# A change to a kernel

A Trainium2 kernel in Tile. Each change is traced through the code before it is run; then its result is given, and at the end why.

## The inputs

From the reference program:

~~~python
D_MODEL = 1024
BATCH = 1
SEQ = 256
DEPTH = 2
N_META = 16
CHUNK = 128
PAD = CHUNK
ROPE_THETA = 10000.0
EPS = 1e-6
LB_FLOOR = 1e-30
RET_HEADS = 4
RET_DK = 128
RET_DV = 256
HG_HEADS = 8
HG_DK = 128
HG_DV = 128
DA_HEADS = 8
DA_DH = 64
DA_DV = 2 * DA_DH
N_BRANCH = 3
BRANCH_WIDTH = 1024
D_FF = 2816
CONV_W = 3
Q_BLOCK = 128
MASK_VALUE = -1e30
RET_QK_W = RET_HEADS * RET_DK
RET_V_W = RET_HEADS * RET_DV
HG_K_W = HG_HEADS * HG_DK
HG_V_W = HG_HEADS * HG_DV
DA_QK_W = DA_HEADS * 2 * DA_DH
DA_V_W = DA_HEADS * DA_DV
IN_SPLITS = (RET_QK_W, RET_QK_W, RET_V_W, RET_V_W, HG_K_W, HG_K_W, HG_V_W, HG_V_W, DA_QK_W, DA_QK_W, DA_V_W, N_BRANCH * D_MODEL)
IN_WIDTH = sum(IN_SPLITS)
F32 = jnp.float32
MLA_HEADS = 4
MLA_Q_RANK = 256
MLA_KV_RANK = 128
MLA_NOPE = 64
MLA_ROPE = 32
MLA_V = 64
CONV_WIDTH = 256
CONV_K = 3
DSA_HEADS = 4
DSA_HEAD_DIM = 64
IDX_HEADS = 8
IDX_DIM = 32
DSA_TOPK_MAX = 256
GLA_HEADS = 4
GLA_DK = 32
GLA_DV = 64
GLA_GATE_RANK = 16
GLA_TAU = 16.0
def setup_inputs(seed=0):
    out = dict(first_inputs(seed))
    for name, value in second_inputs(seed + 1).items():
        if name != "x":
            out[name + "_2"] = value
    return out
def setup_inputs(seed=0):
    import zlib
    import numpy as np
    out = dict(_drawn_inputs(seed))
    spreads = {}
    factors = {'mla_q_norm_g_2': 6.956, 'mla_kv_norm_g_2': 3.991, 'gla_b_gate_2': 2.868}
    for name, (base, spread) in spreads.items():
        noise = np.random.default_rng([zlib.crc32(name.encode()), seed]).standard_normal(out[name].shape)
        drawn = base * np.exp(spread * noise) if base else spread * noise
        out[name] = __import__('jax').numpy.asarray(drawn.astype(out[name].dtype))
    for name, factor in factors.items():
        out[name] = (out[name] * factor).astype(out[name].dtype)
    return out
~~~

## The kernel

This version passes the check below. Parts that the changes do not touch are left out, as marked.

~~~python
import math
from collections import deque
from contextlib import ExitStack
import numpy as np
import concourse.bass as bass
import concourse.tile as tile
from concourse import mybir
from concourse._compat import with_exitstack
F32 = mybir.dt.float32
F32R = mybir.dt.float32r
BF16 = mybir.dt.bfloat16
U8 = mybir.dt.uint8
# ... lines 13 to 16 left out
P = 128
D = 1024
KD = D // P
SEQ = 256
NM = 16
NT = NM + SEQ
# ... lines 23 to 27 left out
LB_FLOOR = 1e-30
# ... lines 29 to 41 left out
LEVELS = (64, 32, 16, 8, 4, 2, 1)
def shape_constants():
# ... lines 44 to 48 left out
    ident = np.eye(P, dtype=f)
    q = np.arange(P)
    caus = np.where(q[None, :] <= q[:, None], 0.0, NEG).astype(f)
    same = (q[:, None] // NM) == (q[None, :] // NM)
    metam = np.where(same & (q[None, :] <= q[:, None]), 0.0, NEG).astype(f)
    a = angles(64)
    r = np.arange(P)
    cda = np.cos(a).T[r % 32]
    sda = np.sin(a).T[r % 32] * np.where((r % 64) < 32, -1.0, 1.0)[:, None]
    a = angles(128)
    cre = np.cos(a).T[r % 64]
    sre = np.sin(a).T[r % 64] * np.where(r < 64, -1.0, 1.0)[:, None]
    inv2 = (f(THETA) ** (-np.arange(16, dtype=f) / f(16))).astype(f)[r % 16]
    sg2 = np.where((r % 32) < 16, -1.0, 1.0)
    even = ((r // NM) % 2 == 0).astype(f)
    cols = np.stack([inv2, sg2, even, 1.0 - even], axis=1)
    c1 = np.concatenate([ident, caus, metam, cda, sda, cre, sre, cols], axis=1).astype(f)
    masks = []
# ... lines 67 to 73 stand in the diff
    k = np.arange(P)
    qq = np.arange(SEQ)
    gap = qq[None, :] - k[:, None]
    d0 = np.where(gap[:, None, :] >= 0, np.exp(lg[None, :, None] * np.maximum(gap, 0)[:, None, :]), 0.0) * sc
    dm = np.zeros((P, 2, SEQ))
    dmm = np.zeros((P, 64))
    for h in range(4):
        for tk in range(NM):
            dm[NM * h + tk, h % 2] = np.exp(lg[h] * (NM + qq - tk)) * sc
            for tq in range(tk, NM):
                dmm[NM * h + tk, NM * h + tq] = np.exp(lg[h] * (tq - tk)) * sc
    rc = np.concatenate([d0.reshape(P, -1), dm.reshape(P, -1), dmm], axis=1).astype(f)
    return {"c1": c1, "lm": lm, "rc": rc}
class Stream:
# ... lines 88 to 94 left out
    def _dma(self):
# ... lines 96 to 98 left out
        nk, nf, srcs, fix = self.chunks[i]
# ... lines 100 to 107 left out
    def _split(self):
# ... lines 109 to 113 left out
        nk, nf = self.chunks[i][:2]
        raw = self.raws.pop(i)
        h = self.hl_pool.tile([P, nk, nf], F32R, name="wh", tag="wh")
        l = self.hl_pool.tile([P, nk, nf], F32R, name="wl", tag="wl")
        with self.tc.high_priority(HPS):
            self.nc.scalar.activation(h, raw, AF.Copy)
            self.nc.vector.tensor_tensor(l, raw, h.bitcast(F32), ALU.subtract)
        self.parts[i] = (h, l)
        self.n_split += 1
        while self.n_dma < min(len(self.chunks), i + 1 + self.raw_bufs):
            self._dma()
    def get(self):
        i = self.n_get
        while self.n_split <= min(i + self.ahead, len(self.chunks) - 1):
            self._split()
        self.n_get += 1
# ... lines 130 to 148 stand in the diff
    V, S, T, G = nc.vector, nc.scalar, nc.tensor, nc.gpsimd
    PSUM = bass.MemoryType.PSUM
    const = ctx.enter_context(tc.tile_pool(name="const", bufs=1))
    rawp = ctx.enter_context(tc.tile_pool(name="rawp", bufs=5))
    hlp = ctx.enter_context(tc.tile_pool(name="hlp", bufs=5))
    ps_lin = ctx.enter_context(tc.tile_pool(name="ps_lin", bufs=4, space=PSUM))
    ps_mx = ctx.enter_context(tc.tile_pool(name="ps_mx", bufs=4, space=PSUM))
    pools = {"n4": 23, "n1": 7}
    def tap(name, ap):
        if taps is not None and name in taps:
            nc.sync.dma_start(taps[name], ap)
    def t4(name, dt=F32, shape=(P, 4, NT)):
        return pools["act"].tile(list(shape), dt, name=name, tag="t4", bufs=pools["n4"])
    def t1(name, dt=F32, shape=(P, 512)):
        return pools["act"].tile(list(shape), dt, name=name, tag="t1", bufs=pools["n1"])
    def sm(name, shape, dt=F32):
        return pools["act"].tile(list(shape), dt, name=name, tag="sm", bufs=16)
    def one(name, shape, dt=F32):
        return pools["act"].tile(list(shape), dt, name=name, tag=name, bufs=1)
    def psm(name, shape):
        return ps_mx.tile(list(shape), F32, name=name, tag="mx")
    tt, ts, stt = V.tensor_tensor, V.tensor_scalar, V.scalar_tensor_tensor
    b1 = ExitStack()
    pools["act"] = b1.enter_context(tc.tile_pool(name="act1", bufs=1))
    c1 = const.tile([P, 3 * P + 4 * NT + 4], F32, name="c1")
    nc.sync.dma_start(c1, a["c1"])
    ident = c1[:, 0:P]
    o0 = 3 * P
# ... lines 177 to 184 stand in the diff
    V.tensor_copy(ident_b, ident)
    caus_b = const.tile([P, P], BF16, name="caus_b")
    V.tensor_copy(caus_b, c1[:, P:2 * P])
    metam_b = const.tile([P, P], BF16, name="metam_b")
    V.tensor_copy(metam_b, c1[:, 2 * P:3 * P])
    ones = const.tile([P, 3, P], F32, name="ones")
    V.memset(ones[:, 0], 1.0 / D)
    V.memset(ones[:, 1], 1.0 / P)
    V.memset(ones[:, 2], 1.0 / 256)
    eps = const.tile([P, 1], F32, name="eps")
    V.memset(eps, EPS)
    rmask = const.tile([P, 4, NT], F32, name="rmask")
    V.memset(rmask, 1.0)
    for t0 in (0, NM, NM + P):
# ... lines 199 to 231 left out
    def add_chunks(w, k0, nk, cols, step, fix=None):
# ... lines 233 to 243 left out
    def add_unit(key, kind, w, nk, cols, fix=None):
        nf = sum(wd for _, wd in cols)
        step = max(1, 1024 // nf)
        add_chunks(w, 0, nk, cols, step, fix)
        units.setdefault(key, []).append((kind, nk, nf, -(-nk // step)))
    def add_feats(key, w, nk, c0, nf, first_k=False):
# ... lines 250 to 257 left out
    for li in range(DEPTH):
# ... lines 259 to 288 left out
    def fix_qup(raw):
        src = raw[:, :, 256:384].rearrange("p k (h c) -> p k h c", c=32)
        dst = raw[:, :, 384:512].rearrange("p k (h c) -> p k h c", c=32)
# ... lines 292 to 294 left out
    for li in range(DEPTH):
# ... lines 296 to 324 left out
    bg = Background()
    def lin(key, xs, n, evac, nbg=1, c0=0):
        idx = 0
        for kind, nk, nf, nch in units[key]:
            nft = nf // P
            if kind == "k":
                pss = [ps_lin.tile([P, 512], F32, name="lin", tag="lin") for _ in range(nft)]
                k = 0
                for _ in range(nch):
                    h, l = st.get()
                    for kk in range(h.shape[1]):
                        xh, xl = xs(k)
                        for f in range(nft):
                            hf, lf = h[:, kk, f * P:(f + 1) * P], l[:, kk, f * P:(f + 1) * P]
                            T.matmul(pss[f][:, :n], hf, xh, start=(k == 0), stop=False)
                            T.matmul(pss[f][:, :n], lf, xh, start=False, stop=False)
                            T.matmul(pss[f][:, :n], hf, xl, start=False, stop=(k == nk - 1))
                        k += 1
                for f in range(nft):
# ... lines 344 to 350 stand in the diff
                    ps = ps_lin.tile([P, 512], F32, name="lin", tag="lin")
                    k = 0
                    for h, l in chs:
                        for kk in range(h.shape[1]):
                            xh, xl = xs(k)
                            hf, lf = h[:, kk, f * P:(f + 1) * P], l[:, kk, f * P:(f + 1) * P]
                            T.matmul(ps[:, :n], hf, xh, start=(k == 0), stop=False)
                            T.matmul(ps[:, :n], lf, xh, start=False, stop=False)
                            T.matmul(ps[:, :n], hf, xl, start=False, stop=(k == nk - 1))
                            k += 1
# ... lines 361 to 372 stand in the diff
        r = pool(name + "r", shape=shape)
        S.activation(u, ms, AF.Ln, bias=eps[:shape[0]])
        S.activation(r0, u, AF.Exp, scale=-0.5)
        stt(u, ms, EPS, r0, ALU.add, ALU.mult)
        stt(u, u, -0.5, r0, ALU.mult, ALU.mult)
        stt(r, u, 1.5, r0, ALU.add, ALU.mult)
        return r
    def split(h, l, x):
        S.activation(h, x, AF.Copy)
        tt(l, x, h.bitcast(F32), ALU.subtract)
# ... lines 383 to 393 left out
        def tile(self, j, x):
            self.x.append(x)
            gc = vcol(self.g, self.gi * KD + j)
            h, l = self.raw(j)
            S.activation(h, x, AF.Identity, scale=gc)
            stt(l, x, gc, h.bitcast(F32), ALU.mult, ALU.subtract)
            if j == 0:
                S.activation(self.acc, x, AF.Square)
            else:
                sq = t1("xsq", shape=(P, self.n))
                S.activation(sq, x, AF.Square)
                tt(self.acc, self.acc, sq, ALU.add)
            if j == KD - 1:
                ms = psm("xms", (P, self.n))
                T.matmul(ms, ones[:, 0], self.acc, start=True, stop=True)
                self.R = rsqrt(ms, (P, self.n), "xr", t1)
# ... lines 410 to 442 left out
    def v_natural(vT, name):
        res = t4(name, shape=(P, 2, 4, P))
        for i in range(2):
            pt = psm("pvt", (P, 4, P))
            for h in range(4):
                T.transpose(pt[:, h], vT[:, h, NM + i * P:NM + (i + 1) * P], ident)
            S.activation(res[:, i], pt, AF.Copy)
        return res
    def mixer1(li, xp):
        R = xp.R
        xp.normalize()
        S.preload_act_table_set(LNEXP)
        if li:
# ... lines 456 to 623 stand in the diff
                finish_pair(1, g, hp, po, ones[:, 1], sg=gt[:, 2 * hp:2 * hp + 2, NM:])
                yield
        def finish_pair(b, g, hp, po, on, sg=None, gcol=None):
            o = t1("fo", shape=(P, 2, SEQ))
            S.activation(o, po, AF.Copy)
# ... lines 629 to 633 left out
            if gcol is None:
                tt(o, o, sg, ALU.mult)
# ... lines 636 to 639 left out
            dl = BL[b][g][:, 2 * hp:2 * hp + 2, NM:]
            split(dh, dl, o)
        def finish_meta(b, po, on, sg=None, gcol=None):
            o = t1("fo", shape=(P, P))
            S.activation(o, po, AF.Copy)
            sq = t1("fsq", shape=(P, P))
            tt(sq, o, o, ALU.mult)
            ms = psm("fms", (P, P))
            T.matmul(ms, on, sq, start=True, stop=True)
            r = rsqrt(ms, (P, P), "fr")
            if gcol is None:
                tt(o, o, sg, ALU.mult)
                tt(o, o, r, ALU.mult)
            else:
                stt(o, o, gcol, r, ALU.mult, ALU.mult)
            ov = o.rearrange("p (h t) -> p h t", t=NM)
# ... lines 656 to 714 stand in the diff
        nc.sync.dma_start(lp, bass.AP(tensor=lsrc.tensor, offset=lsrc.offset + li * 256, ap=[[0, P], [64, 4], [1, 64]]))
        lpr = t1("lpr", shape=(P, 2, 64))
        tt(lpr, lp.rearrange("p (a b) c -> p a b c", b=2)[:, :, 0], lp.rearrange("p (a b) c -> p a b c", b=2)[:, :, 1], ALU.mult)
        lsum = sm("lsum", (P, 2))
        V.tensor_reduce(lsum, lpr, AX.X, ALU.add)
        S.activation(lsum, lsum, AF.Exp)
        nlam = one("nlam", [P, 2], F32)
        tt(nlam[:, 0:1], lsum[:, 1:2], lsum[:, 0:1], ALU.subtract)
        ts(nlam[:, 0:1], nlam[:, 0:1], -lam_init, None, ALU.add)
        ts(nlam[:, 1:2], vcol("sub", li), 1.0 - lam_init, None, ALU.mult)
        dm = {n: one(f"dm{n}", (P, 8, NM)) for n in ("q", "k")}
        dvst = one("dvst", [P, P], F32)
        def da(g, q, k, vT):
# ... lines 728 to 730 left out
            pt = psm("pvs", (P, P))
            vm = t1("vm", shape=(P, 4, NM))
# ... lines 733 to 737 left out
            for hp in range(2):
                w = t4("daw", shape=(P, 2, n0 + n1))
                for j in range(2):
# ... lines 741 to 744 left out
                    for m in range(2):
                        r0 = 64 * m
# ... lines 747 to 760 left out
                r0 = 64 * g + 32 * hp
# ... lines 762 to 785 left out
        def da_meta():
            p = t1("dmp", shape=(P, 2, P))
            nmx, sums = sm("nmx", (P, 2)), sm("dsum", (P, 2))
            for m in range(2):
                r0 = 64 * m
                ps = psm("dps", (P, P))
                T.matmul(ps, dm["q"][r0:r0 + 64].rearrange("p h t -> p (h t)"),
                         dm["k"][r0:r0 + 64].rearrange("p h t -> p (h t)"), start=True, stop=False)
                T.matmul(ps, ident_b, metam_b, start=False, stop=True)
                V.tensor_reduce(nmx[:, m:m + 1], ps, AX.X, ALU.max, negate=True)
                S.activation(p[:, m], ps, AF.Exp, bias=nmx[:, m:m + 1], accum_out=sums[:, m:m + 1])
            V.reciprocal(sums, sums)
            ts(sums[:, 1:2], sums[:, 1:2], nlam[:, 0:1], None, ALU.mult)
            w = t1("dmw", shape=(P, P))
            ts(w, p[:, 0], sums[:, 0:1], None, ALU.mult)
            stt(w, p[:, 1], sums[:, 1:2], w, ALU.mult, ALU.add)
            pw = psm("dpw", (P, P))
            T.transpose(pw, w, ident)
            wt = t1("dmwt", shape=(P, P))
            V.tensor_copy(wt, pw)
            po = psm("dmpo", (P, P))
            T.matmul(po, dvst, wt, start=True, stop=True)
            yield
            finish_meta(2, po, ones[:, 1], gcol=nlam[:, 1:2])
            yield
        for g in range(2):
            q, k, vT = (t4(f"d{n}") for n in ("q", "k", "v"))
            lin((li, "dk", g), xp.xs, NT, lambda i, ps: rope_tile(k[:, i], ps, cda, sda, 32, 1.0), 2)
# ... lines 814 to 821 stand in the diff
        rvst = one("rvst", [64, 2, P], F32)
        rsg = one("rsg", [P, 2, 4, NM], F32)
        def ret(g, vT, gt, rcd, rcm):
            vn = v_natural(vT, "rvn")
            vm = t1("vm", shape=(P, 2, 2, NM))
            V.tensor_copy(vm, vT.rearrange("p (a b) t -> p b a t", b=2)[:, :, :, 0:NM])
            for hf in range(2):
                pt = psm("pvs", (P, P))
                T.matmul(pt[32 * g:32 * g + 32], vm[:, hf].rearrange("p a t -> p (a t)"), ident, start=True, stop=True)
                V.tensor_copy(rvst[32 * g:32 * g + 32, hf], pt[32 * g:32 * g + 32])
            yield
            kmp = t1("rkmp", shape=(P, 2, 32))
# ... lines 834 to 837 left out
            r0 = 32 * g
            for j in range(2):
                T.matmul(pm[r0:r0 + 32, j], kmp[:, j], rq[:, 2 * g + j, NM:], start=True, stop=True)
            atm = t1("ratm", shape=(P, 2, SEQ))
            tt(atm[r0:r0 + 32], pm[r0:r0 + 32], rcm[r0:r0 + 32, 0:2 * SEQ].rearrange("p (a b) -> p a b", b=SEQ), ALU.mult)
            yield
            for j in range(2):
# ... lines 845 to 848 left out
                at = t1("rat", shape=(P, 3 * P))
# ... lines 850 to 869 left out
        def ret_meta(rcm):
            ps = psm("rps", (P, 64))
            km, qm = t1("rkm", shape=(P, 4, NM)), t1("rqm", shape=(P, 4, NM))
            V.tensor_copy(km, rk[:, :, 0:NM])
            V.tensor_copy(qm, rq[:, :, 0:NM])
            T.matmul(ps[0:64], km.rearrange("p h t -> p (h t)"), qm, start=True, stop=True)
            at = t1("rat", shape=(64, 64))
            tt(at, ps[0:64], rcm[0:64, 2 * SEQ:2 * SEQ + 64], ALU.mult)
            po = psm("rpo", (P, 2, 64))
            for hf in range(2):
                T.matmul(po[:, hf], rvst[:, hf], at, start=True, stop=True)
            o = t1("fo", shape=(P, 2, 64))
            S.activation(o, po, AF.Copy)
            sq = t1("fsq", shape=(P, 2, 64))
            tt(sq, o, o, ALU.mult)
            ms = psm("fms", (P, 64))
            T.matmul(ms, ones[:, 2], sq[:, 0], start=True, stop=False)
            T.matmul(ms, ones[:, 2], sq[:, 1], start=False, stop=True)
            r = rsqrt(ms, (P, 64), "fr")
            yield
            tt(o, o, rsg.rearrange("p b h t -> p b (h t)"), ALU.mult)
            tt(o, o, r[:, None, :].to_broadcast([P, 2, 64]), ALU.mult)
            for g in range(2):
                for hf in range(2):
                    ov = o[:, hf].rearrange("p (h t) -> p h t", t=NM)[:, 2 * g:2 * g + 2]
                    dh = BH[0][g].rearrange("p (a b) t -> p a b t", b=2)[:, :, hf, 0:NM]
                    dl = BL[0][g].rearrange("p (a b) t -> p a b t", b=2)[:, :, hf, 0:NM]
                    split(dh, dl, ov)
            yield
        rcd, rcm = t4("rcd", shape=(P, 4, SEQ)), t4("rcm", shape=(P, 2 * SEQ + 64))
        nc.sync.dma_start(rcd, a["rc"][:, 0:4 * SEQ].rearrange("p (h q) -> p h q", q=SEQ))
        nc.sync.dma_start(rcm, a["rc"][:, 4 * SEQ:])
        for g in range(2):
# ... lines 903 to 915 stand in the diff
            sig = [t4("mg0"), t4("mg1")]
            def ev_g(i, ps):
                S.activation(sig[i // 4][:, i % 4], ps, AF.Copy)
                if i == KD - 1:
                    sigmoid([(t, t) for t in sig])
# ... lines 921 to 928 stand in the diff
                tap(f"b{li}{b}h{i}", BH[b][i].bitcast(F32))
            def ev_b(i, ps):
                sg, yt = sig[i // 4][:, i % 4], y[i // 4][:, i % 4]
                if bi == 0:
                    tt(yt, ps, sg, ALU.mult)
                else:
                    tt(sg, ps, sg, ALU.mult)
                    tt(yt, yt, sg, ALU.add)
                if bi == 2:
                    split(yH[i // 4][:, i % 4], yL[i // 4][:, i % 4], yt)
            lin((li, "wb", b), lambda k: (BH[b][k // 4][:, k % 4], BL[b][k // 4][:, k % 4]), NT, ev_b, 3)
        xp2 = XPrep("nffn", li, NT)
# ... lines 941 to 949 left out
    for li in range(DEPTH):
        for part in range(2):
# ... lines 952 to 957 left out
            pt = psm("pcv", (P, 88))
            T.transpose(pt, rows, ident[0:88, 0:88])
            V.tensor_copy(cvw[:, li, 88 * part:88 * part + 88], pt)
    def ffn1(li, xp, nxt, last):
        R = xp.R
# ... lines 963 to 976 left out
        for j in range(KF // 2):
            gs = {}
            def ev(i, ps):
# ... lines 980 to 989 left out
        t0 = NM if last else 0
# ... lines 991 to 1000 left out
        def tile(self, j, x):
            if j == 0:
                S.activation(self.acc, x, AF.Square)
            else:
                sq = t1("xsq", shape=(P, self.n))
                S.activation(sq, x, AF.Square)
                tt(self.acc, self.acc, sq, ALU.add)
    for li in range(DEPTH):
# ... lines 1009 to 1027 left out
    R = rsqrt(ms, (P, SEQ), "xr")
# ... lines 1029 to 1057 left out
        S.activation(cos2, r, AF.Sin, scale=-1.0, bias=hpi)
# ... lines 1059 to 1070 left out
    for li in range(DEPTH):
# ... lines 1072 to 1077 left out
    def mixer2(li, xp):
        R = xp.R
# ... lines 1080 to 1083 left out
        def rows(dst, scale=1.0):
            def ev(i, ps):
# ... lines 1086 to 1139 left out
        def indexer():
# ... lines 1141 to 1147 left out
            for h in range(8):
                r0 = 32 * (h % 4)
# ... lines 1150 to 1163 left out
            for x, dst, n in ((s0, sel0, P), (s1, sel1, N2)):
# ... lines 1165 to 1174 left out
                V.tensor_copy(dst, x)
                yield
# ... lines 1177 to 1180 left out
        def ev_b(i, ps):
            if i == 0:
                tt(ckv, ps, R, ALU.mult)
            else:
                for q in range(2):
# ... lines 1186 to 1192 stand in the diff
        tt(sq, cq, cq, ALU.mult)
        ms = psm("mms", (P, N2))
        for j in range(2):
            T.matmul(ms, ones[:, 2], sq[:, j], start=(j == 0), stop=(j == 1))
        Rq = rsqrt(ms, (P, N2), "mq")
# ... lines 1198 to 1200 left out
        T.matmul(ms, ones[:, 1], sk, start=True, stop=True)
# ... lines 1202 to 1222 left out
        sg = w2("gsig")
# ... lines 1224 to 1236 left out
        def mla():
            pt = psm("mpv", (P, 2, 2, P))
            for j in range(2):
                for i in range(2):
                    T.transpose(pt[:, i, j], vT2[:, j, i * P:(i + 1) * P], ident)
            vn = t1("mvn", shape=(P, 2, 2 * P))
            S.activation(vn, pt.rearrange("p i j c -> p i (j c)"), AF.Copy)
            yield
            def scores(h):
# ... lines 1246 to 1252 stand in the diff
                T.matmul(pt[:, i], dvT[64:128, i * P:(i + 1) * P], ident[64:128, 64:128], start=True, stop=True)
            vn = t1("dvn2", shape=(P, 2, 64))
            S.activation(vn, pt, AF.Copy)
            yield
            def scores(h):
# ... lines 1258 to 1264 stand in the diff
            z, e = t1("gz", shape=(P, N2)), t1("ge", shape=(P, N2))
            ts(z, pz, vcol("gb", li), None, ALU.add)
            stt(e, z, -1.0, z, ALU.mult, ALU.min)
            S.activation(e, e, AF.Exp)
            S.activation(e, e, AF.Ln, bias=1.0)
            stt(z, z, 0.0, e, ALU.min, ALU.subtract)
            ts(z, z, 1.0 / 16, None, ALU.mult)
            cb = t1("gcb", shape=(P, N2))
            V.tensor_tensor_scan(cb, gmask, z, 0.0, ALU.mult, ALU.add)
            pt = psm("gpv", (P, 2, 2, P))
# ... lines 1275 to 1280 left out
            at = gat
            yield
            for n, s in enumerate((1, 2, 4, 8, 16, 32, 64)):
                qb, kb = qk2[n % 2]
                d = t1("gd", shape=(P, N2))
                def vw(x):
                    return x.rearrange("p (b c) -> p b c", c=2 * s)
                nb = N2 // (2 * s)
# ... lines 1289 to 1300 left out
            qb, kb = qk2[1]
# ... lines 1302 to 1313 left out
            for hp in range(2):
                po = psm("gpo", (P, N2))
                for j in range(2):
                    h = 2 * hp + j
                    T.matmul(po[64 * j:64 * j + 64], vn[:, 0, 64 * h:64 * h + 64], at[:, h, 0:2], start=True, stop=False)
                    T.matmul(po[64 * j:64 * j + 64, P:], vn[:, 1, 64 * h:64 * h + 64], at[:, h, 2], start=False, stop=True)
                pd = psm("gpd", (P, N2))
                T.matmul(pd, bones[:, hp], prod, start=True, stop=True)
                o = t1("go", shape=(P, N2))
                tt(o, pd, gv[:, hp], ALU.mult)
# ... lines 1324 to 1326 left out
                ms = psm("gms", (P, N2))
                T.matmul(ms, bo64, s_, start=True, stop=True)
                r = rsqrt(ms, (P, N2), "gr")
                stt(o, o, vcol("gn", li), r, ALU.mult, ALU.mult)
# ... lines 1331 to 1337 stand in the diff
        tt(cx, cx, cc, ALU.mult)
        def ev_cb(i, ps):
            y = t1("cy", shape=(P, N2))
            wc = [vcol("cw", 6 * li + 2 * j + i) for j in range(3)]
            u = cx[:, i]
            ts(y, u, wc[2], None, ALU.mult)
            stt(y[:, 1:], u[:, :N2 - 1], wc[1], y[:, 1:], ALU.mult, ALU.add)
            stt(y[:, 2:], u[:, :N2 - 2], wc[0], y[:, 2:], ALU.mult, ALU.add)
            tt(y, y, ps, ALU.mult)
            split(CH[1][:, i], CL[1][:, i], y)
        lin((li, "2cb"), xp.xs, N2, ev_cb, 2)
        y = [None, None]
        for bi, b in enumerate(BR2):
            sig = [w2("mg") for _ in range(4)]
            def ev_gate(i, ps):
                S.activation(half(sig, i), ps, AF.Copy)
                if i == KD - 1:
                    sigmoid([(t, t) for t in sig])
# ... lines 1356 to 1363 stand in the diff
            def ev_br(i, ps):
                sg, yt = half(sig, i), half(y, i)
                if bi == 0:
                    tt(yt, ps, sg, ALU.mult)
                else:
                    tt(sg, ps, sg, ALU.mult)
                    tt(yt, yt, sg, ALU.add)
# ... lines 1371 to 1382 left out
    qk2 = [[con2.tile([P, N2], F32, name=f"{n}c{i}") for n in "qk"] for i in range(2)]
    for pair in qk2:
# ... lines 1385 to 1389 left out
    for t0 in (0, P):
# ... lines 1391 to 1400 left out
        def tile(self, j, x):
            if j == 0:
                S.activation(self.acc, x, AF.Square)
            else:
                sq = t1("xsq", shape=(P, N2))
                S.activation(sq, x, AF.Square)
                tt(self.acc, self.acc, sq, ALU.add)
            xg = t1("xg", shape=(P, N2))
            S.activation(xg, x, AF.Identity, scale=vcol("afin", j))
            for i in range(2):
                T.transpose(self.po[i][j // 4][:, j % 4], xg[:, i * P:(i + 1) * P], ident)
# ... lines 1412 to 1424 left out
    def ffn2(li, xp, nxt):
        R = xp.R
# ... lines 1427 to 1429 left out
        for j in range(KF // 2):
            gs = {}
            def ev(i, ps):
# ... lines 1433 to 1452 left out
    for li in range(DEPTH):
# ... lines 1454 to 1481 left out
~~~

## The check

Each version is built for the chip and then run in the instruction-level simulator with its race detector on. The run must end, and the outputs must be finite and agree with the reference within bounds. A version can fail by a data race, a semaphore race, a deadlock, NaN or inf, wrong values, a read of memory that it has not written, or a refusal by the build. The simulator fills memory that was never written with NaN and refuses most reads of bytes that still belong to an earlier tile. Tile gives a tile its slot at its first write; tiles of one tag take their slots in the order in which the code first writes them, while other ready work may be reordered; a deadlock over slots is found when the kernel is built.

## Change 1, to the kernel above

~~~diff
--- before.py
+++ after.py
@@ -67,7 +67,6 @@
     for s in LEVELS:
         blk = (q[:, None] // (2 * s)) == (q[None, :] // (2 * s))
         masks.append(blk & ((q[:, None] % (2 * s)) < s) & ((q[None, :] % (2 * s)) >= s))
-    masks.append(masks[-1] | np.eye(P, dtype=bool))
     lm = np.stack(masks, axis=1).reshape(P, -1).astype(f)
     lg = np.log1p(-np.exp2(-5.0 - np.arange(4, dtype=np.float64)))
     sc = 128.0 ** -0.5
@@ -130,19 +129,36 @@
         return self.parts.pop(i)
 class Background:
     def __init__(self):
-        self.q = deque()
-    def add(self, g):
-        self.q.append(g)
-    def step(self, n=1):
-        while n > 0 and self.q:
+        self.lanes = [deque(), deque(), deque()]
+        self.turn = 0
+        self.credit = 0.0
+    def add(self, g, lane=0, key=None):
+        self.lanes[lane].append((key, g))
+    def _one(self, lane):
+        q = self.lanes[lane]
+        while q:
             try:
-                next(self.q[0])
-                n -= 1
+                next(q[0][1])
+                return True
             except StopIteration:
-                self.q.popleft()
-    def drain(self):
-        while self.q:
-            self.step(1)
+                q.popleft()
+        return False
+    def step(self, n):
+        self.credit += n
+        while self.credit >= 1:
+            self.credit -= 1
+            for _ in self.lanes:
+                self.turn = (self.turn + 1) % len(self.lanes)
+                if self._one(self.turn):
+                    break
+            else:
+                self.credit = 0.0
+    def need(self, *keys):
+        def left():
+            return [l for l, q in enumerate(self.lanes) if any(k in keys for k, _ in q)]
+        while left():
+            for l in left():
+                self._one(l)
 @with_exitstack
 def kernel_body(ctx: ExitStack, tc: tile.TileContext, a: dict, taps=None, stop=None):
     nc = tc.nc
@@ -177,8 +193,8 @@
     cda, sda = c1[:, o0:o0 + NT], c1[:, o0 + NT:o0 + 2 * NT]
     cre, sre = c1[:, o0 + 2 * NT:o0 + 3 * NT], c1[:, o0 + 3 * NT:o0 + 4 * NT]
     ccol = c1[:, o0 + 4 * NT:]
-    lmask = const.tile([P, len(LEVELS) + 1, P], U8, name="lmask")
-    lmf = t4("lmf", shape=(P, len(LEVELS) + 1, P))
+    lmask = const.tile([P, len(LEVELS), P], U8, name="lmask")
+    lmf = t4("lmf", shape=(P, len(LEVELS), P))
     nc.sync.dma_start(lmf, a["lm"].rearrange("p (m q) -> p m q", q=P))
     V.tensor_copy(lmask, lmf)
     ident_b = const.tile([P, P], BF16, name="ident_b")
@@ -344,7 +360,7 @@
                     with tc.high_priority(HPE):
                         evac(idx, pss[f][:, :n])
                     idx += 1
-                    bg.step(nbg)
+                    bg.step(nbg * nk / KD)
             else:
                 chs = [st.get() for _ in range(nch)]
                 for f in range(nft):
@@ -361,12 +377,14 @@
                     with tc.high_priority(HPE):
                         evac(idx, ps[:, :n])
                     idx += 1
-                    bg.step(nbg)
-    def sigmoid(pairs):
-        for o, i in pairs:
-            ins = S.activation(o, i, AF.Sigmoid)
+                    bg.step(nbg * nk / KD)
+    def act_batch(ops):
+        for o, i, fn in ops:
+            ins = S.activation(o, i, fn)
         with tc.issue_after(ins.ins), tc.high_priority(HP):
             S.preload_act_table_set(LNEXP)
+    def sigmoid(pairs):
+        act_batch([(o, i, AF.Sigmoid) for o, i in pairs])
     def rsqrt(ms, shape, name, pool=t1):
         u = pool(name + "u", shape=shape)
         r0 = pool(name + "r0", shape=shape)
@@ -456,168 +474,117 @@
             h0, h1 = vcol("lb", 0, 8), vcol("lb", 8, 8)
             m = sm("lbm", (P, 8))
             tt(m, h0, h1, ALU.max)
-            d0, d1 = sm("lbd0", (P, 8)), sm("lbd1", (P, 8))
-            tt(d0, h0, m, ALU.subtract)
-            tt(d1, h1, m, ALU.subtract)
-            e0, e1 = sm("lbe0", (P, 8)), sm("lbe1", (P, 8))
-            S.activation(e0, d0, AF.Exp)
-            S.activation(e1, d1, AF.Exp)
-            tt(e0, e0, e1, ALU.add)
-            S.activation(e1, e0, AF.Ln)
-            lbt = one("lbt", [P, 3, 8], F32)
-            tt(lbt[:, 0], d0, e1, ALU.subtract)
-            tt(lbt[:, 1], d1, e1, ALU.subtract)
-            ts(lbt[:, 1], lbt[:, 1], math.log(LB_FLOOR), None, ALU.max)
-            tt(lbt[:, 2], lbt[:, 0], lbt[:, 1], ALU.subtract)
+            lbt = one("lbt", [P, 2, 8], F32)
+            for i, h in enumerate((h0, h1)):
+                tt(lbt[:, i], h, m, ALU.subtract)
+            S.activation(lbt, lbt, AF.Exp)
+            tt(m, lbt[:, 0], lbt[:, 1], ALU.add)
+            V.reciprocal(m, m)
+            for i in range(2):
+                tt(lbt[:, i], lbt[:, i], m, ALU.mult)
+            ts(lbt[:, 1], lbt[:, 1], LB_FLOOR, None, ALU.max)
         BH = {b: [None, None] for b in range(3)}
         BL = {b: [None, None] for b in range(3)}
         def new_branch(b, g):
             BH[b][g] = t4(f"bh{b}{g}", F32R)
             BL[b][g] = t4(f"bl{b}{g}", F32R)
-        hm = {n: one(f"hm{n}", (P, 8, NM)) for n in ("q", "k", "cb", "sg")}
         hvst = one("hvst", [P, P], F32)
-        qk = [[t4(f"{n}b{i}", shape=(P, 4, SEQ)) for n in "qk"] for i in range(2)]
-        for pair in qk:
-            for t in pair:
-                G.memset(t, 0.0)
-        def hgrn(g, f, q, vT, gt):
+        hmat = one("hmat", [P, 64], F32)
+        hsg = one("hsg", [P, 8, NM], F32)
+        def hgrn(g, f, k, q, vT, gt):
             hs = range(4)
-            e = t4("he")
-            ls = t4("hls")
-            S.activation(e, f, AF.Abs)
-            S.activation(e, e, AF.Exp, scale=-1.0)
-            S.activation(e, e, AF.Ln, bias=1.0)
-            stt(ls, f, 0.0, e, ALU.min, ALU.subtract)
-            stt(f, f, 0.0, e, ALU.max, ALU.add)
-            yield
-            k = t4("hk")
-            if li == 0:
-                S.activation(k, f, AF.Exp, scale=-1.0)
-                ts(f, ls, -math.log(LB_FLOOR), None, ALU.add)
-                ts(ls, ls, math.log(LB_FLOOR), None, ALU.max)
-            else:
-                for h in hs:
-                    hh = 4 * g + h
-                    S.activation(k[:, h], f[:, h], AF.Exp, scale=-1.0, bias=lbt[:, 0, hh:hh + 1])
-                for h in hs:
-                    hh = 4 * g + h
-                    ts(f[:, h], ls[:, h], lbt[:, 2, hh:hh + 1], None, ALU.add)
-                    ts(ls[:, h], ls[:, h], lbt[:, 0, hh:hh + 1], lbt[:, 1, hh:hh + 1], ALU.add, ALU.max)
-            yield
-            S.activation(e, f, AF.Abs)
-            S.activation(e, e, AF.Exp, scale=-1.0)
-            S.activation(e, e, AF.Ln, bias=1.0)
-            lf = f
-            tt(lf, ls, e, ALU.add)
-            cbt = t4("hcb")
-            V.tensor_tensor_scan(cbt.rearrange("p h t -> p (h t)"), rmask.rearrange("p h t -> p (h t)"),
-                                 lf.rearrange("p h t -> p (h t)"), 0.0, ALU.mult, ALU.add)
-            cb = cbt[:, :, NM:]
-            yield
-            V.tensor_copy(hm["cb"][:, 4 * g:4 * g + 4], cbt[:, :, 0:NM])
-            V.tensor_copy(hm["q"][:, 4 * g:4 * g + 4], q[:, :, 0:NM])
-            V.tensor_copy(hm["k"][:, 4 * g:4 * g + 4], k[:, :, 0:NM])
-            tap(f"lf{li}{g}", lf)
-            tap(f"k{li}{g}", k)
+            m0 = 64 * g
+            qf = t4("hqf")
+            tt(qf, q, f, ALU.mult)
+            at0 = t4("hat0", shape=(P, 4, SEQ))
+            at1 = t1("hat1", shape=(P, 4, P))
+            eb, ebt, o = {1: f}, t4("heb"), 0
+            for s in (2, 4, 8, 16, 32, 64, 128):
+                nb = (NT if s <= NM else SEQ) // s
+                eb[s] = ebt.rearrange("p h t -> p (h t)")[:, o:o + 4 * nb].rearrange("p (h b) -> p h b", h=4)
+                o += 4 * nb
+            def level(qx, mask):
+                km = t1("hkm", shape=(P, 4, NM))
+                S.activation(km, k[:, :, 0:NM], AF.Copy)
+                for i, dst in ((0, at0[:, :, 0:P]), (1, at1)):
+                    ps = psm("hps", (P, 4, P))
+                    sl = slice(NM + i * P, NM + i * P + P)
+                    for h in hs:
+                        T.matmul(ps[:, h], k[:, h, sl], qx[:, h, sl], start=True, stop=True)
+                    mask(dst, ps, lambda m: m[:, None, :].to_broadcast([P, 4, P]))
+                ps = psm("hps", (P, 64))
+                T.matmul(ps[m0:m0 + 64], km.rearrange("p h t -> p (h t)"), qx[:, :, 0:NM], start=True, stop=True)
+                mask(hmat[m0:m0 + 64], ps[m0:m0 + 64], lambda m: m[m0:m0 + 64, m0:m0 + 64])
+            def update(s):
+                o = 0 if s < NM else NM
+                e = eb[s][:, :, 1:] if s == NM else eb[s]
+                ev = e.rearrange("p h (b c) -> p h b c", c=2)
+                nb = (NT - o) // (2 * s)
+                for x, a0, c in ((k, 0, 1), (qf, s, 0)):
+                    xv = x[:, :, o:].rearrange("p h (b c) -> p h b c", c=2 * s)[:, :, :, a0:a0 + s]
+                    tt(xv, xv, ev[:, :, :, c:c + 1].to_broadcast([P, 4, nb, s]), ALU.mult)
+                tt(eb[2 * s], ev[:, :, :, 0], ev[:, :, :, 1], ALU.mult)
+            level(q, lambda dst, ps, at: tt(dst, ps, at(ident), ALU.mult))
+            yield
             vn = v_natural(vT, "hv")
-            pt = psm("pvs", (P, P))
             vm = t1("vm", shape=(P, 4, NM))
             V.tensor_copy(vm, vT[:, :, 0:NM])
-            T.matmul(pt[64 * g:64 * g + 64], vm.rearrange("p h t -> p (h t)"), ident, start=True, stop=True)
-            V.tensor_copy(hvst[64 * g:64 * g + 64], pt[64 * g:64 * g + 64])
-            yield
-            at0 = t4("hat0", shape=(P, 4, SEQ))
-            at1 = t1("hat1", shape=(P, 4, P))
-            G.memset(at0, 0.0)
-            G.memset(at1, 0.0)
-            qx, kx = q[:, :, NM:], k[:, :, NM:]
-            qb, kb = qk[0]
-            def pv2(t, s):
-                return t.rearrange("p h (b c) -> p h b c", c=2 * s)
-            eo = t4("heo", shape=(P, 2, 4, P))
-            lfo = pv2(lf[:, :, NM:], 1)[:, :, :, 1]
-            S.activation(eo[:, 0], lfo, AF.Exp)
-            S.activation(eo[:, 1], lfo, AF.Exp, scale=-1.0)
-            tt(pv2(qb, 1)[:, :, :, 1], pv2(qx, 1)[:, :, :, 1], eo[:, 0], ALU.mult)
-            tt(pv2(kb, 1)[:, :, :, 1], pv2(kx, 1)[:, :, :, 1], eo[:, 1], ALU.mult)
-            S.activation(pv2(qb, 1)[:, :, :, 0], pv2(qx, 1)[:, :, :, 0], AF.Copy)
-            S.activation(pv2(kb, 1)[:, :, :, 0], pv2(kx, 1)[:, :, :, 0], AF.Copy)
-            def small_level(qb, kb, mi):
-                for i, dst in ((0, at0[:, :, 0:P]), (1, at1)):
-                    ps = psm("hps", (P, 4, P))
-                    for h in hs:
-                        T.matmul(ps[:, h], kb[:, h, i * P:(i + 1) * P], qb[:, h, i * P:(i + 1) * P], start=True, stop=True)
-                    V.copy_predicated(dst, lmask[:, mi][:, None, :].to_broadcast([P, 4, P]), ps)
-            small_level(qb, kb, len(LEVELS))
-            yield
-            def level(s, bufs, kdst=None):
-                qb, kb = bufs
-                if kdst is None:
-                    kdst = pv2(kb, s)[:, :, :, 0:s]
-                dl = t4("hdl", shape=(P, 4, SEQ))
-                cv, d4 = pv2(cb, s), pv2(dl, s)
-                nb = SEQ // (2 * s)
-                tt(d4, cv, cv[:, :, :, s - 1:s].to_broadcast([P, 4, nb, 2 * s]), ALU.subtract)
-                S.activation(d4[:, :, :, 0:s], d4[:, :, :, 0:s], AF.Exp, scale=-1.0)
-                S.activation(d4[:, :, :, s:], d4[:, :, :, s:], AF.Exp)
-                tt(kdst, pv2(kx, s)[:, :, :, 0:s], d4[:, :, :, 0:s], ALU.mult)
-                tt(pv2(qb, s)[:, :, :, s:], pv2(qx, s)[:, :, :, s:], d4[:, :, :, s:], ALU.mult)
-            nb_i = 1
-            for s in (2, 4, 8, 16):
-                level(s, qk[nb_i % 2])
-                small_level(*qk[nb_i % 2], LEVELS.index(s))
-                nb_i += 1
+            pt = psm("pvs", (P, P))
+            T.matmul(pt[m0:m0 + 64], vm.rearrange("p h t -> p (h t)"), ident, start=True, stop=True)
+            V.tensor_copy(hvst[m0:m0 + 64], pt[m0:m0 + 64])
+            yield
+            for s in (1, 2, 4, 8):
+                level(qf, lambda dst, ps, at: V.copy_predicated(dst, at(lmask[:, LEVELS.index(s)]), ps))
                 yield
+                update(s)
+                yield
+            s = NM
+            for i, dst in ((0, at0[:, :, 0:P]), (1, at1)):
+                ps = psm("hps", (P, 4, P))
+                sl = slice(NM + i * P, NM + i * P + P)
+                for h in hs:
+                    T.matmul(ps[:, h], k[:, h, sl], qf[:, h, sl], start=True, stop=True)
+                V.copy_predicated(dst, lmask[:, LEVELS.index(s)][:, None, :].to_broadcast([P, 4, P]), ps)
+            kmp = t1("hkmp", shape=(P, 4, 32))
+            G.memset(kmp, 0.0)
+            for par in range(2):
+                V.tensor_copy(kmp.rearrange("p (a b) c -> p a b c", b=2)[:, :, par, NM * par:NM * par + NM],
+                              k[:, :, 0:NM].rearrange("p (a b) c -> p a b c", b=2)[:, :, par])
+            yield
+            update(s)
+            yield
             for s in (32, 64):
-                qb, kb = qk[nb_i % 2]
-                nb_i += 1
-                level(s, (qb, kb), kb[:, :, 0:P].rearrange("p h (b c) -> p h b c", c=s))
-                ps = psm("hps", (P, 4, P))
-                for h in hs:
-                    qv = qb[:, h].rearrange("p (b c) -> p b c", c=2 * s)[:, :, s:]
-                    T.matmul(ps[:, h], kb[:, h, 0:P], qv, start=True, stop=True)
-                for b in range(P // s):
-                    i, o = divmod(b * 2 * s, P)
-                    dst = at0 if i == 0 else at1
-                    S.activation(dst[o:o + s, :, o + s:o + 2 * s], ps[b * s:(b + 1) * s, :, b * s:(b + 1) * s], AF.Copy)
+                ps = psm("hps", (P, 2, 4, s))
+                for i in range(2):
+                    for o in range(0, P, 2 * s):
+                        t0 = NM + i * P + o
+                        for h in hs:
+                            T.matmul(ps[o:o + s, i, h], k[:, h, t0:t0 + s], qf[:, h, t0 + s:t0 + 2 * s], start=True, stop=True)
+                for i, dst in ((0, at0), (1, at1)):
+                    for o in range(0, P, 2 * s):
+                        S.activation(dst[o:o + s, :, o + s:o + 2 * s], ps[o:o + s, i], AF.Copy)
                 yield
-            qb, kb = qk[nb_i % 2]
-            for h in hs:
-                S.activation(kb[:, h, 0:P], cb[:, h, 0:P], AF.Exp, scale=-1.0, bias=cb[:, h, P - 1:P])
-            S.activation(qb, cb, AF.Exp)
-            tt(kb[:, :, 0:P], kb[:, :, 0:P], kx[:, :, 0:P], ALU.mult)
-            tt(qb, qb, qx, ALU.mult)
+                update(s)
+                yield
             ps = psm("hps", (P, 4, P))
             for h in hs:
-                T.matmul(ps[:, h], kb[:, h, 0:P], qb[:, h, P:], start=True, stop=True)
+                T.matmul(ps[:, h], k[:, h, NM:NM + P], qf[:, h, NM + P:], start=True, stop=True)
             S.activation(at0[:, :, P:], ps, AF.Copy)
             yield
-            ee = sm("hee", (P, 4))
-            S.activation(ee, cb[:, :, P - 1], AF.Exp)
-            for h in hs:
-                ts(qb[:, h, P:], qb[:, h, P:], ee[:, h:h + 1], None, ALU.mult)
-            kmp = t1("hkmp", shape=(P, 4, 32))
-            V.memset(kmp, 0.0)
-            cbm = hm["cb"][:, 4 * g:4 * g + 4]
-            km = t1("hkm", shape=(P, 4, NM))
-            tt(km, cbm, cbm[:, :, NM - 1:NM].to_broadcast([P, 4, NM]), ALU.subtract)
-            S.activation(km, km, AF.Exp, scale=-1.0)
-            for par in range(2):
-                tt(kmp.rearrange("p (a b) c -> p a b c", b=2)[:, :, par, NM * par:NM * par + NM],
-                   km.rearrange("p (a b) c -> p a b c", b=2)[:, :, par],
-                   hm["k"][:, 4 * g:4 * g + 4].rearrange("p (a b) c -> p a b c", b=2)[:, :, par], ALU.mult)
+            tt(qf[:, :, NM + P:], qf[:, :, NM + P:], eb[128][:, :, 0:1].to_broadcast([P, 4, P]), ALU.mult)
+            yield
             atm = t1("hatm", shape=(P, 2, SEQ))
             ps = psm("hpsm", (P, 2, SEQ))
             for h in hs:
-                r0 = 64 * g + 32 * (h // 2)
-                T.matmul(ps[r0:r0 + 32, h % 2], kmp[:, h], qb[:, h], start=True, stop=True)
-            S.activation(atm[64 * g:64 * g + 64], ps[64 * g:64 * g + 64], AF.Copy)
+                r0 = m0 + 32 * (h // 2)
+                T.matmul(ps[r0:r0 + 32, h % 2], kmp[:, h], qf[:, h, NM:], start=True, stop=True)
+            S.activation(atm[m0:m0 + 64], ps[m0:m0 + 64], AF.Copy)
             yield
             for hp in range(2):
                 po = psm("hpo", (P, 2, SEQ))
                 for j in range(2):
                     h = 2 * hp + j
-                    r0 = 64 * g + 32 * hp
+                    r0 = m0 + 32 * hp
                     T.matmul(po[:, j], vn[:, 0, h], at0[:, h], start=True, stop=False)
                     T.matmul(po[:, j, P:], vn[:, 1, h], at1[:, h], start=False, stop=False)
                     T.matmul(po[:, j], hvst[r0:r0 + 32], atm[r0:r0 + 32, j], start=False, stop=True)
@@ -656,59 +623,43 @@
             for g in range(2):
                 split(BH[b][g][:, :, 0:NM], BL[b][g][:, :, 0:NM], ov[:, 4 * g:4 * g + 4])
         def hgrn_meta():
-            qm, km, cbm = (hm[n].rearrange("p h t -> p (h t)") for n in ("q", "k", "cb"))
-            at = t1("hmat", shape=(P, P))
-            G.memset(at, 0.0)
-            for s in (1, 2, 4, 8):
-                d = t1("hmd", shape=(P, P))
-                q1, k1 = t1("hmq1", shape=(P, P)), t1("hmk1", shape=(P, P))
-                def vw(x):
-                    return x.rearrange("p (b c) -> p b c", c=2 * s)
-                nb = P // (2 * s)
-                tt(vw(d), vw(cbm), vw(cbm)[:, :, s - 1:s].to_broadcast([P, nb, 2 * s]), ALU.subtract)
-                if s == 1:
-                    S.activation(q1, d, AF.Exp)
-                    S.activation(k1, d, AF.Exp, scale=-1.0)
-                    tt(q1, q1, qm, ALU.mult)
-                    tt(k1, k1, km, ALU.mult)
-                else:
-                    V.tensor_copy(q1, qm)
-                    V.tensor_copy(k1, km)
-                    S.activation(vw(d)[:, :, 0:s], vw(d)[:, :, 0:s], AF.Exp, scale=-1.0)
-                    S.activation(vw(d)[:, :, s:], vw(d)[:, :, s:], AF.Exp)
-                    tt(vw(k1)[:, :, 0:s], vw(km)[:, :, 0:s], vw(d)[:, :, 0:s], ALU.mult)
-                    tt(vw(q1)[:, :, s:], vw(qm)[:, :, s:], vw(d)[:, :, s:], ALU.mult)
-                ps = psm("hmps", (P, P))
-                T.matmul(ps, k1, q1, start=True, stop=True)
-                mi = len(LEVELS) if s == 1 else LEVELS.index(s)
-                V.copy_predicated(at, lmask[:, mi], ps)
-                yield
             po = psm("hmpo", (P, P))
-            T.matmul(po, hvst, at, start=True, stop=True)
-            finish_meta(1, po, ones[:, 1], sg=hm["sg"].rearrange("p h t -> p (h t)"))
-            yield
-        def silu_inplace(gt, name):
-            sg = t4(name)
-            sigmoid([(sg, gt)])
-            tt(gt, gt, sg, ALU.mult)
-        def run_rows(key, dst, nbg=1, first=False):
+            for m0 in (0, 64):
+                T.matmul(po[:, m0:m0 + 64], hvst[m0:m0 + 64], hmat[m0:m0 + 64], start=True, stop=True)
+            finish_meta(1, po, ones[:, 1], sg=hsg.rearrange("p h t -> p (h t)"))
+            yield
+        def run_rows(key, dst, nbg=1, first=False, col=None):
             def ev(i, ps):
-                if first:
+                if first and col is not None:
+                    stt(dst[:, i], ps, col(i), R, ALU.mult, ALU.mult)
+                elif first:
                     tt(dst[:, i], ps, R, ALU.mult)
+                elif col is not None:
+                    S.activation(dst[:, i], ps, AF.Identity, scale=col(i))
                 else:
                     S.activation(dst[:, i], ps, AF.Copy)
             lin(key, xp.raw if first else xp.xs, NT, ev, nbg)
         for g in range(2):
             f, q, vT, gt = (t4(f"h{n}") for n in ("f", "q", "v", "g"))
             run_rows((li, "hf", g), f, first=(g == 0))
-            run_rows((li, "hq", g), q, first=(g == 0))
+            one_lb = (lambda i: lbt[:, 0, 4 * g + i:4 * g + i + 1]) if li else None
+            run_rows((li, "hq", g), q, first=(g == 0), col=one_lb)
             run_rows((li, "hi", g), vT)
             run_rows((li, "hg", g), gt)
-            silu_inplace(gt, "hsig")
-            V.tensor_copy(hm["sg"][:, 4 * g:4 * g + 4], gt[:, :, 0:NM])
+            k = t4("hk")
+            S.activation(k, f, AF.Sigmoid, scale=-1.0)
+            S.activation(f, f, AF.Sigmoid)
+            act_batch([(gt, gt, AF.Silu)])
+            if li:
+                for h in range(4):
+                    hh = 4 * g + h
+                    S.activation(f[:, h], f[:, h], AF.Identity, scale=lbt[:, 0, hh:hh + 1], bias=lbt[:, 1, hh:hh + 1])
+            else:
+                ts(f, f, LB_FLOOR, None, ALU.add)
+            V.tensor_copy(hsg[:, 4 * g:4 * g + 4], gt[:, :, 0:NM])
             new_branch(1, g)
-            bg.add(hgrn(g, f, q, vT, gt))
-        bg.add(hgrn_meta())
+            bg.add(hgrn(g, f, k, q, vT, gt), 0, ("h", g))
+        bg.add(hgrn_meta(), 0, "hm")
         lam_init = 0.8 - 0.6 * math.exp(-0.3 * li)
         lp = t1("lp", shape=(P, 4, 64))
         lsrc = a["da_lambda"]
@@ -814,8 +765,8 @@
             lin((li, "dq", g), xp.xs, NT, lambda i, ps: rope_tile(q[:, i], ps, cda, sda, 32, 0.125), 2)
             run_rows((li, "dv", g), vT, 2)
             new_branch(2, g)
-            bg.add(da(g, q, k, vT))
-        bg.add(da_meta())
+            bg.add(da(g, q, k, vT), 1, ("d", g))
+        bg.add(da_meta(), 1, "dm")
         rq, rk = t4("rq"), t4("rk")
         lin((li, "rk", 0), xp.xs, NT, lambda i, ps: rope_tile(rk[:, i], ps, cre, sre, 64, 1.0), 2)
         lin((li, "rq", 0), xp.xs, NT, lambda i, ps: rope_tile(rq[:, i], ps, cre, sre, 64, 1.0), 2)
@@ -903,13 +854,13 @@
             vT, gt = t4("rv"), t4("rg")
             run_rows((li, "rv", g), vT, 2)
             run_rows((li, "rg", g), gt, 2)
-            silu_inplace(gt, "rsig")
+            act_batch([(gt, gt, AF.Silu)])
             for j in range(2):
                 for hf in range(2):
                     V.tensor_copy(rsg[:, hf, 2 * g + j], gt[:, 2 * j + hf, 0:NM])
             new_branch(0, g)
-            bg.add(ret(g, vT, gt, rcd, rcm))
-        bg.add(ret_meta(rcm))
+            bg.add(ret(g, vT, gt, rcd, rcm), 1, ("r", g))
+        bg.add(ret_meta(rcm), 1, "rm")
         y = [None, None]
         yH, yL = [None, None], [None, None]
         for bi, b in enumerate((1, 2, 0)):
@@ -921,8 +872,8 @@
             lin((li, "mg", b), xp.xs, NT, ev_g, 3)
             if bi == 0:
                 y = [t4("y0"), t4("y1")]
+            bg.need(*{1: ("hm",), 2: ("dm",), 0: ("rm",)}[b])
             if bi == 2:
-                bg.drain()
                 yH = [t4(f"yh{i}", F32R) for i in range(2)]
                 yL = [t4(f"yl{i}", F32R) for i in range(2)]
             for i in range(2):
@@ -1186,7 +1137,7 @@
                     tt(dkr[64 * q:64 * q + 64], ps[0:64], R[0:64], ALU.mult)
                 tt(dvT[64:128], ps[64:128], R[64:128], ALU.mult)
         lin((li, "2b"), xp.raw, N2, ev_b)
-        bg.add(indexer())
+        bg.add(indexer(), 0, 'ix')
         qh, ql = w2("mqh", F32R), w2("mql", F32R)
         kh, kl = w2("mkh", F32R, 1), w2("mkl", F32R, 1)
         sq = t1("msq", shape=(P, 2, N2))
@@ -1246,7 +1197,7 @@
                 r, b = 64 * (h % 2), 32 * h
                 return [(qn[r:r + 64, h // 2], kn[r:r + 64, h // 2]), (qr[b:b + 32], krr[b:b + 32])]
             yield from attention(0, scores, caus_b, caus_b, lambda h, i: vn[:, i, 64 * h:64 * h + 64])
-        bg.add(mla())
+        bg.add(mla(), 2, 0)
         def dsa():
             pt = psm("dpv", (P, 2, 64))
             for i in range(2):
@@ -1258,7 +1209,7 @@
                 r = 64 * (h % 2)
                 return [(dq[r:r + 64, h // 2], dkr[r:r + 64])]
             yield from attention(2, scores, sel0, sel1, lambda h, i: vn[:, i])
-        bg.add(dsa())
+        bg.add(dsa(), 0, 2)
         def gla():
             pz = psm("gz", (P, N2))
             T.matmul(pz, gup[96:128, li], glw[96:128], start=True, stop=True)
@@ -1331,7 +1282,7 @@
                 tt(o, o, gr[:, hp], ALU.mult)
                 split(CH[3][:, hp], CL[3][:, hp], o)
                 yield
-        bg.add(gla())
+        bg.add(gla(), 1, 3)
         cc, cx = w2("cc"), w2("cx")
         lin((li, "2cc"), xp.xs, N2, rows(cc), 2)
         lin((li, "2cx"), xp.xs, N2, rows(cx), 2)
@@ -1356,8 +1307,8 @@
             lin((li, "2gate", b), xp.xs, N2, ev_gate, 2)
             if bi == 0:
                 y = [w2("y") for _ in range(4)]
+            bg.need(b)
             if bi == 3:
-                bg.drain()
                 yH = [w2("yh", F32R) for _ in range(4)]
                 yL = [w2("yl", F32R) for _ in range(4)]
             tap(f"c{li}{b}h", CH[b].bitcast(F32))
~~~

### Trace

1. The hunks, in order.
- Constants: the eighth mask goes; `lm` and `lmask` hold 7 masks.
- `Background`: three lanes, `credit`, `need(*keys)`; `lin` steps `nbg * nk / KD`.
- `act_batch` generalises `sigmoid`.
- `lbt` becomes [P,2,8], in the linear domain.
- `hm` and `qk` go; `hmat` [P,64] and `hsg` arrive.
- `hgrn` is rewritten: `qf`, `ebt`, `level`, `update`, PSUM tag "mx", tags t4 and t1; the memsets of `at0` and `at1` go.
- `hgrn_meta`: two matmuls into `po`.
- `run_rows` gains `col`; `k`, `f`, `gt` come from Sigmoid and Silu.
- `bg.add` takes lanes and keys; `drain` becomes `need` in both mixers.

2. Who writes `at0`, `at1`, `hmat` before `copy_predicated`? `level(q, ... tt(dst, ps, at(ident), ALU.mult))` writes `at0[:, :, 0:P]`, all of `at1` and `hmat[m0:m0 + 64]`, zero off the diagonal. `S.activation(at0[:, :, P:], ps, AF.Copy)` writes the other half of `at0` before `po` reads it. g=0 and g=1 fill both halves of `hmat` ahead of `hgrn_meta`, all on lane 0. The removed memsets are replaced.

3. Is `ebt` large enough? Its flat row has 4·272 = 1088 elements. nb runs 136, 68, 34, 17 for s = 2 to 16, then 8, 4, 2. The sum is 269, times 4 is 1076, below 1088.

4. Shapes of `update`. s=1: `ev` from `f` is [P,4,136,2], nb = 272/2 = 136, `eb[2]` has 136. s=8: `ev` has 17 pairs, nb = 272/16 = 17. s=16: o=16, `eb[16][:, :, 1:]` has 16 entries, 8 pairs, nb = 256/32 = 8, `eb[32]` has 8. s=64: 2 pairs, nb=2, `eb[128]` has 2. Each `eb[s]` is written by `update(s/2)` before its read.

5. The arithmetic. `qf = q·f`. Before level s, `qf[t]` carries the product of f from the start of its s-block to t, and `k[u]` the product from u+1 to the end of its s-block. `update` multiplies the left half of `k` by the right block's product (c=1) and the right half of `qf` by the left block's product (c=0), which keeps both. The mask selects row u in the left half and column t in the right half, matching `lhsT=k`. After `update(64)`, `eb[128][:, :, 0:1]` extends the second chunk of `qf` to the start of the sequence. `kmp` copies meta `k` after `update(8)`, and `update(16)` onward starts at o=16. The factor 1−lb, formerly the bias `lbt[:, 0]` on `k`, now scales `q` through `one_lb`; the product is unchanged. f = lbt0·sigmoid + lbt1 matches the old log form. All factors are below 1, so nothing overflows.

6. Operands. The DVE ops in `level` take one PSUM input and one SBUF input; `hmat[m0:]`, `ps[m0:]` and `ident[m0:, m0:]` all start at m0. `stt(dst, ps, col(i), R, ...)` has a [P,1] pointer scalar. `xv` and the broadcast `ev` have three free dims. `ps` [P,4,128], [P,2,4,64] and `po` fit 512 fp32. For s=32, M=32, outputs start at partitions 0 and 64; K=128, so these are column tiles of one row tile, which may share a bank.

7. Does `need` emit everything before it is read? `need("hm")` runs lane 0 until `hgrn_meta` is popped, so both `hgrn` finish first; "dm" and "rm" do the same on lane 1. In `mixer2`, `indexer` precedes `dsa` on lane 0, so `sel0` and `sel1` are written first. `mla` (key 0), `dsa` (key 2) and `gla` (key 3) match `CH[b]`; `need(1)` finds no key and returns, as `ev_cb` wrote `CH[1]` inline. With lambdas, `LEVELS.index(s)` is evaluated inside `level`, before the `yield`. Emission order holds.

8. Can slots deadlock? `at1` and `kmp` hold two t1 slots of 7 through `hgrn`; `finish_pair` adds `o`, a square and three from `rsqrt`, while lane 1 may hold `atm` across a yield. t4: two groups hold f, q, vT, gt, k, bh, bl = 14; the running `hgrn` adds `qf`, `at0`, `ebt`, `vn`; the four `qk` tiles are gone. `da` and `ret` tiles join toward 23. `da_meta` holds `po` of tag "mx" across a yield, 1 of 4. The peak depends on the unit sizes and on `da`, whose lines are left out, so this stays open.

9. `hgrn_meta`, run by hand. `po = psm("hmpo", (P, P))` is 512 bytes per partition, one bank.
- m0=0: `T.matmul(po[:, 0:64], hvst[0:64], hmat[0:64], start=True, stop=True)`. K=64, operands start at partition 0: rows 0–63 of the array. Output partitions 0–127.
- m0=64: `T.matmul(po[:, 64:128], hvst[64:128], hmat[64:128], ...)`. Operands start at partition 64: rows 64–127. Output partitions 0–127, same bank.
Does the second `start=True` harm the first result? It clears bits, not data, and the first group has ended, so the values survive.

10. Are those two writes kept apart? The Trainium skill, "TensorE: Matmul & The Clock Gate", says the row tile follows the operands' start partition and that matmuls in distinct row groups run concurrently, a few ns apart. The Trainium skill, "PSUM — Partial Sum Buffer", says different row tiles must not access one bank at the same time, that software must synchronise them, and that such a pair in one bank and quadrant raises the collision error at 4 or more fp32 columns. Here each writes 64 columns on all four quadrants. Tile gives two TensorE instructions queue order only. The two matmuls are adjacent, with no yield between them, and their columns are disjoint. The inputs of both were written in `hgrn`, well before. No line puts a wait between them. The old code used one K=128 matmul, `T.matmul(po, hvst, at, ...)`. By contrast `da_meta` takes a fresh `psm("dps")` for each r0.

11. Remaining row-tile neighbours. In the `hp` loop the K=32 matmul at `hvst[r0:r0 + 32]` follows K=128 matmuls whose rows overlap its own, and r0 is fixed within one `po`. The `atm` matmuls are K=128. `hgrn_meta` is the only new pair on disjoint rows.

12. Weighing. Steps 2 to 7 close: first writes, shapes, values and emission order hold. A slot deadlock (step 8) would surface at build, earlier than anything else, but it is only possible and rests on unseen counts. The pair in steps 9 and 10 is certain on every schedule, first in layer 0. The forecast is a PSUM bank conflict between the two row-tile matmuls of `hgrn_meta`, reported as a data race.

Verdict before the run: it fails with a data race (chance of passing: 17 in 100).

### Result

The version failed with a data race.

~~~text
PsumBankConflict: PSUM bank conflict (core 0): PE WRITE(hmpo_2499) and the earlier PE WRITE(hmpo_2499) both use PSUM bank 7, partitions 0-31, and nothing orders them: the earlier instruction is PE instruction #1411 and engine PE is only synchronized with PE instructions through #1381. PSUM collision: two Tensor Engine matmuls from different row tiles (stationary operands at SBUF partitions 0 and 64, tiling mode 64x128) write the same PSUM bank quadrant (partitions 0-127 and 0-127) without ordering. The PE array runs different row tiles of one tiling mode concurrently; on trn2 this is NRT error 1004 (PSUM_COLLISION) at 4 or more fp32 columns per matmul and silently wrong sums at 1-2 columns.
Prior Instruction I-2500 :  PE Matmult wait:S[DVE_49]>=275 out=[dt.float32@hmpo_2499_set:[[128, 128], [1, 64]]] in=[dt.float32@hmat_293_set:[[64, 64], [1, 64]], dt.float32@hvst_292_set:[[128, 64], [1, 128]]] start_tensor_calc=True stop_tensor_calc=True tile_size=(64, 128) tile_position=(0, 0) 
Current Instruction I-2501 :  PE Matmult out=[dt.float32@hmpo_2499_set+64:[[128, 128], [1, 64]]] in=[dt.float32@hmat_293_set+4096:[[64, 64], [1, 64]], dt.float32@hvst_292_set+8192:[[128, 64], [1, 128]]] start_tensor_calc=True stop_tensor_calc=True tile_size=(64, 128) tile_position=(64, 0) 
~~~

## Trying a fix

Steps 9 and 10 found it: I-2500 at tile_position (0, 0) and I-2501 at (64, 0) both write `hmpo_2499`, PSUM bank 7, with nothing ordering them. A block-diagonal `hmat` [P, P], zero between the groups, lets one K=128 matmul replace both row tiles and leaves `finish_meta` untouched.

~~~diff
--- before.py
+++ after.py
@@ -490,5 +490,6 @@
             BL[b][g] = t4(f"bl{b}{g}", F32R)
         hvst = one("hvst", [P, P], F32)
-        hmat = one("hmat", [P, 64], F32)
+        hmat = one("hmat", [P, P], F32)
+        G.memset(hmat, 0.0)
         hsg = one("hsg", [P, 8, NM], F32)
         def hgrn(g, f, k, q, vT, gt):
@@ -515,5 +516,5 @@
                 ps = psm("hps", (P, 64))
                 T.matmul(ps[m0:m0 + 64], km.rearrange("p h t -> p (h t)"), qx[:, :, 0:NM], start=True, stop=True)
-                mask(hmat[m0:m0 + 64], ps[m0:m0 + 64], lambda m: m[m0:m0 + 64, m0:m0 + 64])
+                mask(hmat[m0:m0 + 64, m0:m0 + 64], ps[m0:m0 + 64], lambda m: m[m0:m0 + 64, m0:m0 + 64])
             def update(s):
                 o = 0 if s < NM else NM
@@ -625,6 +626,5 @@
         def hgrn_meta():
             po = psm("hmpo", (P, P))
-            for m0 in (0, 64):
-                T.matmul(po[:, m0:m0 + 64], hvst[m0:m0 + 64], hmat[m0:m0 + 64], start=True, stop=True)
+            T.matmul(po, hvst, hmat, start=True, stop=True)
             finish_meta(1, po, ones[:, 1], sg=hsg.rearrange("p h t -> p (h t)"))
             yield
~~~

One matmul over all 128 rows leaves no second row tile in the bank. The memset supplies zeros off the diagonal blocks, so each group keeps its own sums; both halves of `hvst` are written first. `hmat` grows by 256 bytes per partition, while the removed `hm` tiles freed 2048 and `hsg` takes 512, so space holds. The build already passed, which settles slot deadlocks there. A later fault, in layer 1 or `mixer2`, may still have been hidden. Chance of passing: 85 in 100.

The patched version passed the check.

The run confirms that one K=128 matmul into `po` passes the check; the patched version was not run on a chip. The patch cures the fault: no second row tile writes that bank. The three hunks belong together and were tested together. It gives up the [P, 64] `hmat` and the two half-height matmuls; the linear-domain rewrite, the lanes and the keys stay. The check reported no further pair.

## Why change 1 failed

The rule that decides the case comes from the Trainium skill, "PSUM — Partial Sum Buffer": different row tiles of one tiling mode must not write one bank and quadrant unsynchronised, even at disjoint columns. Before the change a single K=128 matmul used all the rows, so no second row tile existed. A chip would be harmed: at 64 columns, above the threshold of 4, that page gives error 1004 (not run on a chip).

The trace in hindsight. Steps 9 and 10 decided it, and they hold. Two details of step 8 are false. First, `kmp` does not hold a t1 slot through `hgrn`. It is first written at s=16 and last read by the matmuls that feed `atm`. During the first `finish_pair` of a group the tiles held are `at1` and `hgrn`'s own `atm`, so the count of two stands there. Second, the sum of 14 t4 tiles for two groups is too high: `new_branch` only calls `tile()`, and `bh` and `bl` take their slots at their first write, in `finish_pair`. When group 1 reaches that write, the code has already made its last use of group 0's `f`, `q`, `vT`, `gt` and `k`. Step 8's doubt is settled: the build produced a program that ran, so no slot deadlock was found. The patched version keeps the lines of steps 3 to 5 and 7, which supports them in the simulator. Step 8 rested on left-out lines of `da` and `finish_pair` and on the unit sizes; step 7's "`sel0` and `sel1` are written first" and "match `CH[b]`" rested partly on left-out lines of `indexer` and `attention`.

To carry over. When two matmuls come from different row tiles of one tiling mode, as when one K=128 matmul is split into two whose operands start at partitions 0 and 64, check whether they write the same PSUM bank and quadrant with nothing ordering them. Disjoint columns of one bank do not protect them; separate PSUM tiles, a wait between them, or, as here, one full-K matmul over a zero-padded operand does.
